# Two-layer block: stick-breaking attention, gated delta rule, cross attention, PEER experts

A Trainium2 kernel in Tile, and a series of changes to it. Each change is traced through the code, then its result is given.

The kernel keeps 256 tokens of width 1024 in `x` and passes them through mixers, cross attention and expert layers. Dense products split float32 operands into F32R high and low halves and sum three matmuls per block in PSUM, while weights arrive by DMA into `raw` and are split into `wh` and `wl`. Most activations are 4 KiB-per-partition tiles of tag `big`, which has 33 slots; small tiles come from pool `sm`, and PSUM tiles from tags `mm` and `ac` with four buffers each. Generators yield costs, by which work such as `sb_attention`, `memory_norm` and the gate product is interleaved in the code order. Data dependencies and slot releases order the engines, and ready instructions may be moved ahead of waiting ones.

## The inputs

The reference program's inputs, by name, type and shape:

~~~text
x: float32 [1, 256, 1024]
mem: float32 [1, 256, 1024]
g_mix: float32 [1, 1024]
w_in: float32 [1, 1024, 5640]
gdn_conv: float32 [1, 4, 1536]
gdn_a_log: float32 [1, 4]
gdn_dt_bias: float32 [1, 4]
gdn_norm_g: float32 [1, 128]
w_sb_up: float32 [1, 512, 1024]
w_gdn_up: float32 [1, 512, 1024]
w_mix_out: float32 [1, 1024, 1024]
g_cross: float32 [1, 1024]
g_mem: float32 [1, 1024]
w_cq: float32 [1, 1024, 1024]
w_ckv: float32 [1, 1024, 2048]
w_co: float32 [1, 1024, 1024]
g_peer: float32 [1, 1024]
w_pq: float32 [1, 1024, 2048]
peer_subkeys: float32 [1, 8, 2, 128, 128]
peer_u: float32 [1, 16384, 1024]
peer_v: float32 [1, 16384, 1024]
g_final: float32 [1024]
norm1_g_2: float32 [1, 1024]
w_in_2: float32 [1, 1024, 5136]
w_gate_up_2: float32 [1, 16, 512]
b_gate_2: float32 [1, 512]
gla_norm_g_2: float32 [1, 512]
sgu_ln_g_2: float32 [1, 512]
sgu_ln_b_2: float32 [1, 512]
sgu_w_2: float32 [1, 4, 128, 128]
sgu_b_2: float32 [1, 4, 128]
w_branch_a_2: float32 [1, 512, 1024]
w_branch_b_2: float32 [1, 512, 1024]
w_out_2: float32 [1, 1024, 1024]
norm2_g_2: float32 [1, 1024]
peer_wq_2: float32 [1, 1024, 2048]
peer_k1_2: float32 [1, 128, 128]
peer_k2_2: float32 [1, 128, 128]
peer_u_2: float32 [1, 16384, 1024]
peer_v_2: float32 [1, 16384, 1024]
final_g_2: float32 [1024]
~~~

## The kernel

This version passes the check below. Parts that the changes do not touch are left out, as marked.

~~~python
from itertools import islice
import numpy as np
import concourse.bass as bass
from concourse import mybir
F32 = mybir.dt.float32
F32R = mybir.dt.float32r
BF16 = mybir.dt.bfloat16
F16 = mybir.dt.float16
I32 = mybir.dt.int32
U32 = mybir.dt.uint32
AF = mybir.ActivationFunctionType
ALU = mybir.AluOpType
AX = mybir.AxisListType
PSUM = bass.MemoryType.PSUM
DRAM = bass.MemoryType.DRAM
T = 256
D = 1024
EPS = 1e-6
NEG = -3.0e38
SM = {}
CT = {}
MIX = set()
RUNS = [(0, 1, 16), (1, 1, 8), (2, 1, 5), (3, 1, 4), (4, 1, 3), (5, 3, 2), (8, 8, 1)]
NC = 50
ORDER = (4, 5, 6, 7, 0, 1, 2, 3, 8, 9, 10, 11)
def _cols(w):
    k, c = w.shape
    return np.ascontiguousarray(w.reshape(k // 128, 128, c // 128, 128).transpose(2, 1, 0, 3))
def _rows(w):
    k, c = w.shape
    return np.ascontiguousarray(w.reshape(k // 256, 2, 128, c).transpose(0, 2, 1, 3))
def _vec(v):
    return np.ascontiguousarray(v.reshape(-1, 128).T)
def _rep(v):
    return np.ascontiguousarray(np.broadcast_to(v.reshape(1, -1), (128, v.size)))
# ... lines 36 to 133 left out
    def __init__(self, tiles):
        self.tiles = tiles
    def __getitem__(self, k):
        return self.tiles[k // 4][:, k % 4, :]
class Blocks:
    def __init__(self, half):
        self.half = half
    def __getitem__(self, k):
        return self.half[k // 4][:, k % 4 * 128:k % 4 * 128 + 128]
def some(*gens):
    for g in gens:
        yield from g
def drain(g):
    for _ in g:
        pass
def weave(a, b):
    for _ in a:
        yield _
        v = next(b, None)
        if v is not None:
            yield v
    yield from b
# ... lines 156 to 171 left out
    def __init__(self, make):
        self.make = make
    def __getattr__(self, name):
        if name not in ("rc", "rb"):
            raise AttributeError(name)
        make, self.make = self.make, None
        make(self)
        return self.__dict__[name]
class Net:
    SPARE = 1.8, 1.2, 1.1
    CONV = 0.7
    AHEAD = 47
    UP = 1.4
    GATES = 0.5, 0.3
    def __init__(self, tc, I, out):
        self.tc, self.nc, self.I, self.out = tc, tc.nc, I, out
        self.fns, self.loaded = [], None
        self.early, self.ready = [], []
    def c(self, name, n=None):
        o, w = CT[name]
        if name in MIX:
            return self.masks[o // 1024][:, o % 1024:o % 1024 + w]
        return self.const[:, o:o + (n or w)]
    def s(self, name):
        o, w = SM[name]
        return self.small[:, o:o + w]
    def big(self, name, shape=(1024,), dt=F32):
        return self.pbig.tile([128] + list(shape), dt, tag="big", name=name)
    def bigs(self, name, n, dt=F32):
        return Vec([self.big(f"{name}{i}", (4, 256), dt) for i in range(n // 4)])
    def mm(self, name="mm"):
        return self.pps.tile([128, 512], F32, tag="mm", bufs=4, name=name)
    def ac(self, name="ac"):
        return self.pps.tile([128, 512], F32, tag="ac", bufs=4, name=name)
    def sm(self, name, n, dt=F32, bufs=1):
        return self.psm.tile([128, n], dt, tag=name, bufs=bufs, name=name)
    def split(self, hi, lo, src):
        self.nc.scalar.activation(hi, src, AF.Copy)
        self.nc.vector.tensor_tensor(lo, src, hi.bitcast(F32), ALU.subtract)
    def load(self, ap):
        raw = self.pw.tile([128, 1024], F32, tag="raw", bufs=RAW, name="raw")
        self.nc.sync.dma_start(raw, ap)
        return raw
    def weight(self, ap):
        if self.ready:
            return self.ready.pop()
        raw = self.early.pop() if self.early else self.load(ap)
        wh, wl = [], []
        for i in range(2):
            wh.append(self.pw.tile([128, 512], F32R, tag="wh", bufs=HALF, name="wh"))
            wl.append(self.pw.tile([128, 512], F32R, tag="wl", bufs=HALF, name="wl"))
            self.split(wh[i], wl[i], raw[:, 512 * i:512 * i + 512])
        return Blocks(wh), Blocks(wl)
    def mm3(self, out, pairs):
        n = 3 * len(pairs)
        i = 0
        for ah, al, bh, bl in pairs:
            for l, r in ((ah, bh), (ah, bl), (al, bh)):
                self.nc.tensor.matmul(out, l, r, start=i == 0, stop=i == n - 1)
                i += 1
    def dense(self, w, n, act, use):
        xh, xl = act
        for ct in range(n):
            wh, wl = self.weight(w[ct].rearrange("p k c -> p (k c)"))
            if ct % 2 == 0:
                ps = self.mm()
            o = ps[:, (ct % 2) * 256:(ct % 2) * 256 + 256]
            self.mm3(o, [(wh[k], wl[k], xh[k], xl[k]) for k in range(8)])
            if ct % 2 == 1 or ct == n - 1:
                use(ct // 2, ps if ct % 2 == 1 else ps[:, :256])
            yield -self.spare
    def dense_half(self, w, n, act, use):
        xh, xl = act
        for cp in range(n):
            wh, wl = self.weight(w[cp].rearrange("p a k c -> p (a k c)"))
            ps = self.mm()
            for a in range(2):
                self.mm3(ps[:, a * 256:a * 256 + 256],
                         [(wh[4 * a + k], wl[4 * a + k], xh[k], xl[k]) for k in range(4)])
            use(cp, ps)
            yield -self.spare
# ... lines 253 to 283 left out
    def spread(self, cols, n, out=None):
        nc = self.nc
        dg = self.big("dg", (8, 128))
        nc.vector.tensor_tensor(dg[:, 0:n, :], self.c("ident").unsqueeze(1).broadcast_to([128, n, 128]),
                                cols.unsqueeze(2).broadcast_to([128, n, 128]), ALU.mult)
        res = []
        for b in range(0, n, 4):
            m = min(4, n - b)
            ps = self.ac("spread")
            nc.tensor.matmul(ps[:, 0:m * 128], self.c("ones"), dg[:, b:b + m, :], start=True, stop=True)
            res.append(ps)
        return res
    def begin(self, x, g, name, stats=True):
        def make(N):
            y = N.work[:, 512:768]
            self.nc.vector.tensor_tensor(y, N.sq[:, 0:256], N.sq[:, 256:512], ALU.add)
            ss = self.ac("ss")
            for th in range(2):
                self.colsum(ss, th, 2, y[:, 128 * th:128 * th + 128])
            v = self.sm("nv", 2)
            self.nc.vector.tensor_scalar(v, ss[:, 0:2], 1.0 / D, EPS, ALU.mult, ALU.add)
            N.rc = self.sm("rc", 2, bufs=3)
            self.rsqrt(N.rc, v, name)
            self.rows(N, name)
        N = Norm(make)
        N.x, N.g, N.sq, N.stats, N.name = x, g, None, stats, name
        N.work = self.big(f"{name}w") if stats else None
        N.act = Vec([]), Vec([])
        for i in range(2):
            N.act[0].tiles.append(self.big(f"{name}h{i}", (4, 256), F32R))
            N.act[1].tiles.append(self.big(f"{name}l{i}", (4, 256), F32R))
        return N
    def feed(self, N, cp):
        self.feed_halves(N, cp)
        if N.stats:
            self.feed_squares(N, cp)
    def feed_halves(self, N, cp):
        nc, x = self.nc, N.x
        for k in (2 * cp, 2 * cp + 1):
            h, l, gk = N.act[0][k], N.act[1][k], N.g[:, k:k + 1]
            if k % 2 == 0 or N.name == "xn":
                nc.scalar.activation(h, x[k], AF.Copy, scale=gk)
            else:
                nc.vector.tensor_scalar(h, x[k], gk, None, ALU.mult)
            nc.vector.scalar_tensor_tensor(l, x[k], gk, h.bitcast(F32), ALU.mult, ALU.subtract)
    def feed_squares(self, N, cp):
        nc = self.nc
        if N.sq is None:
            N.sq = N.work[:, 0:512]
        sq = N.work[:, 512:1024] if cp else N.sq
        nc.scalar.activation(sq.rearrange("p (a t) -> p a t", a=2), N.x.pair(2 * cp), AF.Square)
        if cp:
            nc.vector.tensor_tensor(N.sq, N.sq, sq, ALU.add)
    def norm(self, x, g, name, stats=True):
        N = self.begin(x, g, name, stats)
        for cp in range(4):
            self.feed(N, cp)
        return N
    def colsum(self, ps, c, n, x):
        o, w = CT["pick"]
        self.nc.tensor.matmul(ps[:, 0:128], x, self.const[:, o + 15 - c:o + 143 - c], start=c == 0, stop=c == n - 1)
    def rows(self, N, name):
        N.rb = self.sm("rb", 256, bufs=3)
        self.nc.scalar.activation(N.rb, self.spread(N.rc, 2)[0][:, 0:256], AF.Copy)
    def copies(self, v, N, scale=1.0):
        def use(cp, ps):
            dst = v.tiles[cp // 2][:, 2 * (cp % 2):2 * (cp % 2) + 2, :]
            self.scaled(dst, ps, N, scale)
        return use
    def scaled(self, dst, ps, N, scale=1.0, n=2):
        src = ps.rearrange("p (a t) -> p a t", a=n)
        rb = N.rb.unsqueeze(1).broadcast_to([128, n, 256])
        if scale == 1.0:
            self.nc.vector.tensor_tensor(dst, src, rb, ALU.mult)
        else:
            self.nc.vector.scalar_tensor_tensor(dst, src, scale, rb, ALU.mult, ALU.mult)
    def halves(self, name, n):
        return self.bigs(f"{name}h", n, F32R), self.bigs(f"{name}l", n, F32R)
    def act(self, y, name="xn"):
        h, l = [], []
        for i, t in enumerate(y.tiles):
            h.append(self.big(f"{name}h{i}", (4, 256), F32R))
            l.append(self.big(f"{name}l{i}", (4, 256), F32R))
            for k in range(0, 4, 2):
                self.split(h[i][:, k:k + 2, :], l[i][:, k:k + 2, :], t[:, k:k + 2, :])
        return Vec(h), Vec(l)
    def tables(self, which):
        nc = self.nc
        ld = mybir.InstLoadActFuncSet(name=nc.get_next_instruction_name(), act_func_set_id=which,
                                      engine=mybir.EngineType.Activation)
        nc.scalar.add_instruction(ld)
        for i in self.fns:
            self.after(ld, i)
        self.fns, self.loaded = [], ld
    def after(self, x, y):
        self.tc.add_manual_dep(x, y.name, mybir.DependencyInfo(mybir.DependencyClass.NoSync,
                                                               mybir.DependencyReason.DATA), reason="order")
    def fn(self, *args, **kw):
        i = self.nc.scalar.activation(*args, **kw).ins
        if self.loaded is not None:
            self.after(i, self.loaded)
        self.fns.append(i)
    def sb_attention(self, qk, v, o):
        nc = self.nc
        tt = nc.vector.tensor_tensor
        W = 384
        zs, es, sps = ([self.big(n, (2, W)) for _ in range(4)] for n in ("sbz", "sbe", "sbs"))
        for h in range(8):
            r = slice(64 * (h % 2), 64 * (h % 2) + 64)
            q, k = qk[h // 2][r, :], qk[4 + h // 2][r, :]
            ps = self.ac("z")
            nc.tensor.matmul(ps[:, 0:256], k[:, 0:128], q, start=True, stop=True)
            nc.tensor.matmul(ps[:, 256:384], k[:, 128:256], q[:, 128:256], start=True, stop=True)
            tt(zs[h // 2][:, h % 2, :], ps[:, :W], self.c("mask"), ALU.add)
            yield 0.5
            if h % 2 == 1:
                nc.scalar.activation(es[h // 2], zs[h // 2], AF.Abs)
                nc.vector.tensor_scalar(sps[h // 2], zs[h // 2], 0.0, None, ALU.max)
                yield 0.5
        for e in es:
            self.fn(e, e, AF.Exp, scale=-1.0)
        for e in es:
            self.fn(e, e, AF.Ln, bias=1.0)
        yield 0.1
        for e, sp in zip(es, sps):
            tt(sp, sp, e, ALU.add)
            yield 0.9
        for h in range(8):
            sp = sps[h // 2][:, h % 2, :]
            z = zs[h // 2]
            ps = self.ac("za")
            nc.tensor.matmul(ps[:, 0:256], self.c("ninc"), sp[:, 0:256], start=True, stop=False)
            nc.tensor.matmul(ps[:, 128:256], self.c("nones"), sp[:, 256:384], start=False, stop=True)
            nc.tensor.matmul(ps[:, 256:384], self.c("ninc"), sp[:, 256:384], start=True, stop=True)
            tt(z[:, h % 2, :], z[:, h % 2, :], ps[:, :W], ALU.add)
            yield 0.5
            if h % 2 == 1:
                a = es[h // 2]
                self.fn(a, z, AF.Exp)
                po = self.ac("po")
                for g in range(2):
                    r = slice(64 * g, 64 * g + 64)
                    cs = slice(64 * (h - 1 + g), 64 * (h - 1 + g) + 64)
                    nc.tensor.matmul(po[r, 0:256], v[0][:, cs], a[:, g, 0:256], start=True, stop=False)
                    nc.tensor.matmul(po[r, 128:256], v[1][:, cs], a[:, g, 256:384], start=False, stop=True)
                self.split(o[0][h // 2], o[1][h // 2], po[:, 0:256])
                yield 0.3
    def gdn(self, pads, z, ba, out, ready):
        nc = self.nc
        tt, ts = nc.vector.tensor_tensor, nc.vector.tensor_scalar
        cw = self.s("conv")
        q, k, v = (self.bigs(n, 4) for n in ("cq", "ck", "cv"))
# ... lines 436 to 438 left out
        for ct in ORDER:
# ... lines 440 to 443 left out
            y = x[ct % 4]
            nc.scalar.activation(y, src[:, 0:256], AF.Copy, scale=cw[:, ct * 4:ct * 4 + 1])
            for j in range(1, 4):
                nc.vector.scalar_tensor_tensor(y, src[:, j:j + 256], cw[:, ct * 4 + j:ct * 4 + j + 1], y,
# ... lines 448 to 454 left out
        beta = self.sm("beta", 8).rearrange("p (h c) -> p h c", c=2)
        bf = beta.rearrange("p h c -> p (h c)")
        self.fn(beta.rearrange("p h c -> p c h"), ba[:, :, 0:4], AF.Exp, scale=-1.0)
        ts(bf, bf, 1.0, None, ALU.add)
        nc.vector.reciprocal(bf, bf)
        u = self.sm("gu", 8).rearrange("p (c h) -> p c h", h=4)
        for c in range(2):
            tt(u[:, c, :], ba[:, c, 4:8], self.s("dt_bias"), ALU.add)
        w = self.sm("gw", 8).rearrange("p (c h) -> p c h", h=4)
        nc.scalar.activation(w, u, AF.Abs)
        self.fn(w, w, AF.Exp, scale=-1.0)
        self.fn(w, w, AF.Ln, bias=1.0)
        ts(u, u, 0.0, None, ALU.max)
        tt(u, u, w, ALU.add)
        ea = self.sm("ea", 4)
# ... lines 470 to 478 left out
        ngc, egc, ekd, bg = (cols[:, 8 * i:8 * i + 8] for i in range(4))
        ts(ngc, ps[:, 0:8], -1.0, None, ALU.mult)
        self.fn(egc, ps[:, 0:8], AF.Exp)
        self.fn(ekd, ps[:, 8:16], AF.Exp)
        tt(bg, bf, egc, ALU.mult)
        yield 1.0
        bc8 = lambda x: x.unsqueeze(1).broadcast_to([128, 8, 128])
        col8 = lambda x: x.unsqueeze(2).broadcast_to([128, 8, 128])
        pk = lambda x, p: x[p // 2][:, 128 * (p % 2):128 * (p % 2) + 128]
        ss = self.ac("l2")
        for i, x in enumerate((k, q)):
            sq = self.big("l2sq", (4, 256))
            nc.scalar.activation(sq, x.tiles[0], AF.Square)
            for p in range(8):
                self.colsum(ss, i * 8 + p, 16, sq[:, p // 2, 128 * (p % 2):128 * (p % 2) + 128])
        lv = self.sm("l2v", 16)
        ts(lv, ss[:, 0:16], EPS, None, ALU.add)
        lr = self.sm("l2r", 16)
        self.rsqrt(lr, lv, "l2")
        rq = self.sm("rq", 8)
        ts(rq, lr[:, 8:16], 128.0 ** -0.5, None, ALU.mult)
        for b, rk in enumerate(self.spread(lr[:, 0:8], 8)):
            kv = k.tiles[0][:, 2 * b:2 * b + 2, :].rearrange("p k t -> p (k t)")
            tt(kv, kv, rk, ALU.mult)
# ... lines 503 to 524 left out
        A = self.big("A", (8, 128))
# ... lines 526 to 548 left out
        for s in (2, 4, 8, 16, 32):
            X = self.big("X", (8, 128))
# ... lines 551 to 602 left out
        S = None
        vn = self.big("vnew", (4, 128))
        for n in range(4):
            th, hf = n // 2, n % 2
            R = slice(64 * hf, 64 * hf + 64)
# ... lines 608 to 639 left out
            if hf == 1:
                rt = rq.rearrange("p (h c) -> p c h", c=2)[:, th, :]
                yield from self.head_out(po, th, z[:, th, :], [self.s("gdn_norm_g")] * 4, out, rt)
    def head_out(self, po, th, z, g, out, rq=None, half=False):
        nc = self.nc
        tt, ts = nc.vector.tensor_tensor, nc.vector.tensor_scalar
# ... lines 646 to 682 left out
        def use_a(cp, ps):
            i, sl = half(cp)
            d = flat(gates.tiles[i][:, sl, :])
            stt(d, d, 1.0, ps, ALU.add, ALU.mult)
        def use_b(cp, ps):
            i, sl = half(cp)
            d = flat(gates.tiles[2 + i][:, sl, :])
            stt(d, d, 1.0, ps, ALU.add, ALU.mult)
            nc.vector.tensor_tensor(d, d, flat(gates.tiles[i][:, sl, :]), ALU.add)
            hi, lo = flat(m[0].tiles[i][:, sl, :]), flat(m[1].tiles[i][:, sl, :])
            nc.scalar.activation(hi, d, AF.Copy, scale=0.5)
            stt(lo, d, 0.5, hi.bitcast(F32), ALU.mult, ALU.subtract)
# ... lines 695 to 697 left out
    def add_x(self, N):
        def use(cp, ps):
            d = self.x[:, 2 * cp:2 * cp + 2, :].rearrange("p a t -> p (a t)")
            self.nc.vector.tensor_tensor(d, d, ps, ALU.add)
            self.feed(N, cp)
        return use
    def mixer1(self):
# ... lines 705 to 707 left out
        N = self.begin(self.X, self.s("g_mix"), "xn")
# ... lines 709 to 717 left out
        def use_g(cp, ps):
            for a in range(2):
                ct = ORDER[2 * cp + a]
                nc.vector.tensor_tensor(pads[ct // 3][:, ct % 3, 3:259], ps[:, a * 256:a * 256 + 256], N.rb, ALU.mult)
                ready.add(ct)
        ba = self.sm("ba", 16).rearrange("p (c n) -> p c n", c=2)
        ready = set()
        def use_ba(cp, ps):
            y = self.big("bat", (256,))[0:8]
            nc.vector.tensor_tensor(y, ps[0:8, 0:256], N.rb[0:8], ALU.mult)
            pt = self.ac("bat")
            for th in range(2):
                nc.tensor.transpose(pt[:, th * 8:th * 8 + 8], y[:, th * 128:th * 128 + 128], self.c("ident")[0:8, 0:8])
            nc.vector.tensor_copy(ba, pt[:, 0:16].rearrange("p (c n) -> p c n", c=2))
            ready.add("ba")
        def use_z(th, ps):
            self.fn(z[:, th, :], ps, AF.Silu, scale=N.rc[:, th:th + 1])
            if th == 1:
                ready.add("z")
        dg = self.dense([I["w_g"][c] for c in ORDER], 12, xn, use_g)
        next(dg)
        nc.sync.dma_start(self.const, I["const"])
        for cp in range(4):
            self.feed_squares(N, cp)
# ... lines 742 to 745 left out
        og, osb = self.halves("og", 4), self.halves("osb", 4)
        gates = self.bigs("gate", 16)
        kv = {}
        def fill():
# ... lines 750 to 757 left out
            yield from self.dense_tok(I["w_v"], xn, lambda th, ps: nc.scalar.activation(
                vs[:, th, :], ps, AF.Copy, scale=N.rc[:, th:th + 1]))
            yield from mix(self.sb_attention(qk, [vs[:, 0, :], vs[:, 1, :]], osb),
                           some(weave(self.dense(I["w_gate"], 16, xn, self.copies(gates, N)), self.memory_norm(kv)),
# ... lines 762 to 764 left out
        N = self.begin(self.X, self.s("g_cross"), "hn")
        self.branches(gates, I["w_sbu"], osb, I["w_gdu"], og, I["w_mix"], N)
        return N, kv
    def memory_norm(self, kv):
        m = self.bigs("mem", 8)
        for i, t in enumerate(m.tiles):
            self.nc.sync.dma_start(t, self.I["memT"][:, 4 * i:4 * i + 4, :])
        N = kv["norm"] = self.begin(Rows(m), self.s("g_mem"), "mn")
        for cp in range(4):
            self.feed_halves(N, cp)
            yield 1.0
            self.feed_squares(N, cp)
            yield 0.6
    def memory(self, kv):
        nc, I, N = self.nc, self.I, kv["norm"]
        kv["k"] = kT = self.bigs("ckT", 8)
        yield from self.dense(I["w_ck"], 8, N.act, self.copies(kT, N))
        kv["v"] = v = [self.big(f"cvv{i}", (2, 512)) for i in range(2)]
        yield from self.memory_values(kv, 0)
    def memory_values(self, kv, c):
        N, v = kv["norm"], kv["v"][c]
        yield from self.dense_tok(self.I["w_cv"][c], N.act, lambda mc, ps: self.nc.scalar.activation(
            v[:, mc, :], ps, AF.Copy, scale=N.rc[:, mc:mc + 1]))
    def patterns(self):
        nc = self.nc
        self.iota2 = self.sm("iota2", 256, F16).rearrange("p (i t) -> p i t", t=2)
        nc.vector.tensor_copy(self.iota2, self.c("iota").unsqueeze(2).broadcast_to([128, 128, 2]))
        self.iota16, self.runs16 = (self.sm(n, 256, BF16).rearrange("p (a r) -> p a r", a=16)
                                    for n in ("iota16", "runs16"))
        for y, x in ((self.iota16, self.c("iota", 16)), (self.runs16, self.c("runs"))):
            nc.vector.tensor_copy(y, x.unsqueeze(2).broadcast_to([128, 16, 16]))
    def cross(self, N, kv):
        nc, I, kT, v = self.nc, self.I, kv["k"], kv["v"]
        self.patterns()
        q = self.bigs("cxq", 8)
        oo = Vec([self.big(f"coh{i}", (4, 256), F32R) for i in range(2)]), \
            Vec([self.big(f"col{i}", (4, 256), F32R) for i in range(2)])
        pT, probs = {}, {}
        def weights(h):
            ps = self.ac("cs")
            for th in range(2):
                for kk in range(2):
                    nc.tensor.matmul(ps[:, th * 256:th * 256 + 256], q[2 * h + kk][:, th * 128:th * 128 + 128],
                                     kT[2 * h + kk], start=kk == 0, stop=kk == 1)
            st = self.sm("cst", 6, bufs=2)
            nc.vector.tensor_reduce(st[:, 0:2], ps.rearrange("p (c m) -> p c m", c=2), AX.X, ALU.max)
            nc.vector.tensor_scalar(st[:, 0:2], st[:, 0:2], -1.0, None, ALU.mult)
            p = probs[h] = self.big("cp", (2, 256))
            for th in range(2):
                self.fn(p[:, th, :], ps[:, th * 256:th * 256 + 256], AF.Exp, bias=st[:, th:th + 1],
                                     accum_out=st[:, 2 + th:3 + th])
            nc.vector.reciprocal(st[:, 4:6], st[:, 2:4])
            nc.vector.tensor_tensor(p, p, st[:, 4:6].unsqueeze(2).broadcast_to([128, 2, 256]), ALU.mult)
        def turn(h):
            pt = self.ac("cpt")
            for th in range(2):
                for mc in range(2):
                    nc.tensor.transpose(pt[:, mc * 256 + th * 128:mc * 256 + th * 128 + 128],
                                        probs[h][:, th, mc * 128:mc * 128 + 128], self.c("ident"))
            pT[h] = self.big("pT", (2, 256))
            nc.scalar.activation(pT[h].rearrange("p a t -> p (a t)"), pt, AF.Copy)
        def head(h):
            po = self.ac("cpo")
            for dc in range(2):
                c0 = h * 256 + dc * 128
                for mc in range(2):
                    nc.tensor.matmul(po[:, dc * 256:dc * 256 + 256], v[c0 // 512][:, mc, c0 % 512:c0 % 512 + 128],
                                     pT[h][:, mc, :], start=mc == 0, stop=mc == 1)
            fl = lambda x: x.tiles[h // 2][:, 2 * (h % 2):2 * (h % 2) + 2, :].rearrange("p a t -> p (a t)")
            self.split(fl(oo[0]), fl(oo[1]), po)
        cq = self.copies(q, N, 1.0 / 16)
        def use(cp, ps):
            cq(cp, ps)
            if cp:
                turn(cp - 1)
            weights(cp)
            if 0 < cp < 3:
                head(cp - 1)
# ... lines 843 to 849 left out
        N = self.begin(self.X, self.s("g_peer"), "pn")
        drain(self.dense(I["w_co"], 8, oo, self.add_x(N)))
        return N
    def peer(self, N, g, wpq, sub, shared, u, v, gelu, final):
        nc = self.nc
        tt, ts = nc.vector.tensor_tensor, nc.vector.tensor_scalar
        self.spare = self.SPARE[1]
        xn = Vec([self.big(f"pxh{i}", (4, 256), F32R) for i in range(2)]), \
            Vec([self.big(f"pxl{i}", (4, 256), F32R) for i in range(2)])
        subs = [self.big(f"sub{i}") for i in range(1 if shared else 2)]
        for i, t in enumerate(subs):
            w = min(1024, sub.shape[1])
            nc.sync.dma_start(t[:, :w], sub[:, 1024 * i:1024 * i + w])
        if shared:
            key = lambda h, p: subs[0][:, p * 128:p * 128 + 128]
        else:
            key = lambda h, p: subs[h // 4][:, (h % 4 * 2 + p) * 128:(h % 4 * 2 + p) * 128 + 128]
        st = {(hq, th): self.big(f"S{hq}{th}", (8, 128)) for hq in range(2) for th in range(2)}
        work = [self.big(f"work{i}") for i in range(2)]
        last = []
        def use_q(h, ps):
            qf = self.big("pq", (512,))
            nc.scalar.activation(qf, ps, AF.Copy)
            scores()
            last.append((h, qf))
        def scores():
            if not last:
                return
            h, qf = last.pop()
            for th in range(2):
                pz = self.ac("psc")
                for p in range(2):
                    nc.tensor.matmul(pz[:, p * 128:p * 128 + 128], qf[:, p * 256 + th * 128:p * 256 + th * 128 + 128],
                                     key(h, p), start=True, stop=True)
                nc.scalar.activation(st[h // 4, th][:, 2 * (h % 4):2 * (h % 4) + 2, :],
                                     pz[:, 0:256].rearrange("p (a n) -> p a n", a=2), AF.Copy,
                                     scale=N.rc[:, th:th + 1])
        sel2 = self.big("sel", (2, 3, 128))
        sel = [sel2[:, th] for th in range(2)]
        ids = self.sm("ids", 512, F16).rearrange("p (b c t) -> p b c t", c=2, t=2)
        gate = self.sm("gate", 512, F16).rearrange("p (c t) -> p c t", c=2)
        iota = self.c("iota")
        def route(hq, th):
            S = st[hq, th]
            tv = self.sm("tv", 128).rearrange("p (h q r) -> p h q r", h=4, q=2)
            ti = self.sm("ti", 128, U32).rearrange("p (h q r) -> p h q r", h=4, q=2)
            for a in range(8):
                h, p = a // 2, a % 2
                scr = self.sm("scr", 128, bufs=2)
                v0, v1 = tv[:, h, p, 0:8], tv[:, h, p, 8:16]
                nc.vector.max(v0, S[:, a, :])
                nc.vector.max_index(ti[:, h, p, 0:8], v0, S[:, a, :])
                nc.vector.match_replace(scr, v0, S[:, a, :], NEG)
                nc.vector.max(v1, scr)
                nc.vector.max_index(ti[:, h, p, 8:16], v1, scr)
                yield 1.1
            tf = self.sm("tf", 128).rearrange("p (h q r) -> p h q r", h=4, q=2)
# ... lines 907 to 909 left out
            for a, na, nb in RUNS:
                d = cand[:, :, off:off + na * nb].rearrange("p h (a b) -> p h a b", a=na)
                x = tv[:, :, 0, a:a + na].unsqueeze(3).broadcast_to([128, 4, na, nb])
                y = tv[:, :, 1, 0:nb].unsqueeze(2).broadcast_to([128, 4, na, nb])
                if na == 1:
                    d, x, y = d[:, :, 0, :], x[:, :, 0, :], y[:, :, 0, :]
# ... lines 916 to 919 left out
            w, dw = (self.sm(n, 64).rearrange("p (h a) -> p h a", h=4) for n in ("rw", "rdw"))
            nc.vector.scalar_tensor_tensor(w, tf[:, :, 0, :], 64.0, self.c("runs").unsqueeze(1).broadcast_to([128, 4, 16]),
                                           ALU.mult, ALU.add)
            nc.vector.tensor_copy(dw[:, :, 0:1], w[:, :, 0:1])
            tt(dw[:, :, 1:16], w[:, :, 1:16], w[:, :, 0:15], ALU.subtract)
            yield 1.4
            bv = self.sm("bv", 64).rearrange("p (h r) -> p h r", h=4)
            bp = self.sm("bp", 64, U32).rearrange("p (h r) -> p h r", h=4)
            for h in range(4):
                scr = self.sm("scr2", NC, bufs=2)
                nc.vector.max(bv[:, h, 0:8], cand[:, h, :])
                nc.vector.max_index(bp[:, h, 0:8], bv[:, h, 0:8], cand[:, h, :])
                nc.vector.match_replace(scr, bv[:, h, 0:8], cand[:, h, :], NEG)
                nc.vector.max(bv[:, h, 8:16], scr)
                nc.vector.max_index(bp[:, h, 8:16], bv[:, h, 8:16], scr)
                yield 0.7
            sl = slice(64 * hq, 64 * hq + 64)
            tt(sel[th][:, 2, sl].rearrange("p (h r) -> p h r", h=4), bv, bv[:, :, 0:1].broadcast_to([128, 4, 16]),
               ALU.subtract)
            bf = self.sm("bf", 64, BF16).rearrange("p (h r) -> p h r", h=4)
            nc.vector.tensor_copy(bf, bp)
            prod = work[0].rearrange("p (h a r) -> p h a r", h=4, a=16)
            half = work[1].bitcast(BF16)
            hot, low = (half[:, 1024 * i:1024 * i + 1024].rearrange("p (h a r) -> p h a r", h=4, a=16)
                        for i in range(2))
            over = lambda x: x.unsqueeze(2).broadcast_to([128, 4, 16, 16])
            each = lambda x: x.unsqueeze(3).broadcast_to([128, 4, 16, 16])
            tt(hot, over(bf), self.runs16.unsqueeze(1).broadcast_to([128, 4, 16, 16]), ALU.is_ge)
            yield 0.8
            tt(prod, hot, each(dw), ALU.mult)
            yield 1.1
            ex = self.sm("ex", 64)
# ... lines 952 to 955 left out
            nc.vector.tensor_copy(ei[:, 0:64], ex)
            ts(ei[:, 64:128], ei[:, 0:64], 63, None, ALU.bitwise_and)
            ts(ei[:, 0:64], ei[:, 0:64], 6, None, ALU.arith_shift_right)
            nc.vector.tensor_copy(sel[th][:, 0, sl], ei[:, 0:64])
            tt(bf, bp, ei[:, 64:128].rearrange("p (h r) -> p h r", h=4), ALU.subtract)
            tt(hot, over(bf), self.iota16.unsqueeze(1).broadcast_to([128, 4, 16, 16]), ALU.is_equal)
            yield 1.0
            tt(low, hot, each(tf[:, :, 1, :]), ALU.mult)
            yield 1.1
            for n in (8, 4, 2):
                tt(low[:, :, 0:n, :], low[:, :, 0:n, :], low[:, :, n:2 * n, :], ALU.add)
            tt(sel[th][:, 1, sl].rearrange("p (h r) -> p h r", h=4), low[:, :, 0, :], low[:, :, 1, :], ALU.add)
            yield 0.8
            if hq == 1:
                gt = sel[th][:, 2, :]
                nc.scalar.activation(gt, gt, AF.Exp)
                gt = gt.rearrange("p (h r) -> p h r", h=8)
                z = self.sm("gz", 8)
                nc.vector.tensor_reduce(z, gt, AX.X, ALU.add)
                nc.vector.reciprocal(z, z)
                tt(gt, gt, z.unsqueeze(2).broadcast_to([128, 8, 16]), ALU.mult)
                pt = self.ac("pid")
                for c in range(3):
                    nc.tensor.transpose(pt[:, c * 128:c * 128 + 128], sel[th][:, c, :], self.c("ident"))
                nc.vector.tensor_copy(ids[:, 64 * th:64 * th + 64].rearrange("p b c t -> p c b t"),
                                      pt[:, 0:256].rearrange("p (c b t) -> p c b t", c=2, t=2))
                rest = self.sm("scr", 128, bufs=2)
                nc.scalar.activation(rest, pt[:, 256:384], AF.Copy, scale=GATE)
                part = [gate[:, c, th * 128:th * 128 + 128] for c in range(2)]
                nc.vector.tensor_copy(part[0], rest)
                tt(part[1], rest, part[0], ALU.subtract)
                yield 1.0
        gd = self.pdram.tile([16, 128, 128, 16], F32, tag="gd", name="gd")
        def gates():
            spare = self.big("hots").bitcast(F16).rearrange("p (n b i t) -> p n b i t", n=2, b=4, t=2)
            for t0 in range(0, T, 8):
                if t0 % 16 == 0:
                    gs = [st[t0 // 16 % 2, i].rearrange("p a t -> p (a t)").rearrange("p (i t) -> p i t", t=16)
                          for i in range(2)]
                hot = work[t0 // 8 % 2].bitcast(F16).rearrange("p (b c i t) -> p b c i t", b=4, c=2, t=2)
                part = [hot[:, :, 1], spare[:, t0 // 8 % 2]]
                tt(hot.rearrange("p b c i t -> p (b c) i t"), self.iota2.unsqueeze(1).broadcast_to([128, 8, 128, 2]),
                   ids[:, t0 // 2:t0 // 2 + 4].rearrange("p b c t -> p (b c) t").unsqueeze(2).broadcast_to(
                       [128, 8, 128, 2]), ALU.is_equal)
                yield self.GATES[0]
                yield self.GATES[0]
                for c in (1, 0):
                    tt(part[c], hot[:, :, 1], gate[:, c, t0:t0 + 8].rearrange("p (b t) -> p b t", t=2).unsqueeze(
                        2).broadcast_to([128, 4, 128, 2]), ALU.mult)
                for q in range(2):
                    pg = self.ac("pg")
                    for t in range(4):
                        b, e = 2 * q + t // 2, t % 2
                        for c in range(2):
                            nc.tensor.matmul(pg[:, t * 128:t * 128 + 128], part[c][:, b, :, e], hot[:, b, 0, :, e],
                                             start=c == 0, stop=c == 1)
                    pv = pg.rearrange("p (t i) -> p i t", t=4)
                    s0 = t0 % 16 + 4 * q
                    for i in range(2):
                        nc.scalar.activation(gs[i][:, :, s0:s0 + 4], pv[:, 64 * i:64 * i + 64, :], AF.Copy,
                                             scale=1 / GATE)
                    yield self.GATES[1]
                if t0 % 16 == 8:
                    for i in range(2):
                        nc.sync.dma_start(gd[t0 // 16, :, 64 * i:64 * i + 64, :], gs[i])
        hs = {}
        def up():
            for i0 in range(0, 128, 2):
                if i0 % 4 == 0:
                    hs[i0 // 4] = self.big("hid", (4, 256))
                ps = self.mm("ph")
                for a in range(2):
                    wh, wl = self.weight(u[i0 + a].rearrange("p k c -> p (k c)"))
                    self.mm3(ps[:, a * 256:a * 256 + 256],
                             [(wh[k], wl[k], xn[0][k], xn[1][k]) for k in range(8)])
                    if a == 1:
                        self.fn(hs[i0 // 4][:, i0 % 4:i0 % 4 + 2, :].rearrange("p a t -> p (a t)"), ps,
                                             gelu)
                    yield -self.UP
        dq = self.dense(wpq, 16, N.act, use_q)
        def normalized():
            for k in range(8):
                gk = g[:, k:k + 1]
                y = self.sm("pny", 256, bufs=2)
                nc.vector.scalar_tensor_tensor(y, self.X[k], gk, N.rb, ALU.mult, ALU.mult)
                self.split(xn[0][k], xn[1][k], y)
                yield 0.7
        gt = {}
        ops = {}
        def fetch(i0):
            for th in range(2):
                gt[i0, th] = self.big("gt", (8, 8, 16))
                nc.sync.dma_start(gt[i0, th], gd[8 * th:8 * th + 8, :, i0:i0 + 8, :].rearrange("g j i t -> j g i t"))
        def prep(i0):
            h = hs[i0 // 4]
# ... lines 1051 to 1058 left out
            for i in range(0, 4, 2):
                self.split(ah[:, i:i + 2, :], al[:, i:i + 2, :], h[:, i:i + 2, :])
                yield
        def chain():
# ... lines 1063 to 1080 left out
        def tokens():
            nc.sync.dma_start(gf, final)
            for th in range(2):
                for k in range(8):
                    nc.tensor.matmul(acc[th][k // 4][:, k % 4 * 128:k % 4 * 128 + 128],
                                     self.X[k][:, 128 * th:128 * th + 128], self.c("ident"), start=False, stop=False)
                    if k % 4 == 3:
                        yield
# ... lines 1089 to 1114 left out
    def between(self, acc, gf):
# ... lines 1116 to 1140 left out
        N = self.norm(self.X, gg, "xn", stats=False)
# ... lines 1142 to 1154 left out
        R = Norm(None)
        R.rc = r1
        self.rows(R, "b1")
        def later(first):
            for k in range(8):
                i = nc.vector.scalar_tensor_tensor(self.X[k], self.X[k], self.s("g_final")[:, k:k + 1], R.rb,
                                                   ALU.mult, ALU.mult)
                self.after(i.ins, first)
# ... lines 1163 to 1185 left out
    def mixer2(self, N):
# ... lines 1187 to 1208 left out
        def use_qm(cp, ps):
            if cp == 0:
                nc.scalar.activation(rbq, N.rb, AF.Copy, scale=128.0 ** -0.5)
            for th in range(2):
                src = ps.rearrange("p (a t f c) -> p a t f c", a=2, t=2, f=2)[:, :, th]
                rb = rbq.rearrange("p (t f c) -> p t f c", t=2, f=2)[:, th].unsqueeze(1).broadcast_to([128, 2, 2, 64])
                tt(qm[th][:, 2 * cp:2 * cp + 2, 0:4:3, :], src, rb, ALU.mult)
# ... lines 1216 to 1223 left out
        G = AF.Gelu_apprx_tanh
# ... lines 1225 to 1250 left out
        def gla():
            tt(ks, ks, e, ALU.mult)
            yield 1.1
            S = None
            for n in range(4):
                th, hf = n // 2, n % 2
                R = slice(64 * hf, 64 * hf + 64)
# ... lines 1258 to 1313 left out
            def use_r(th, ps):
                self.fn(rh[:, th, :], ps, AF.Tanh, scale=rc[:, th:th + 1])
                nc.scalar.activation(rt[:, th, :], ps, AF.Copy, scale=N.rc[:, th:th + 1])
                nc.vector.scalar_tensor_tensor(rt[:, th, :], rh[:, th, :], 1.0, rt[:, th, :], ALU.add, ALU.mult)
                if th == 1:
                    ready.append("r")
# ... lines 1320 to 1329 left out
        N = self.begin(self.X, self.s("norm2_g_2"), "pn")
        self.branches(gates, I["w2_ba"], ya, I["w2_bb"], self.act(yb, "yb"), I["w2_out"], N)
        return N
    def run(self):
        tc, nc, I = self.tc, self.nc, self.I
        from contextlib import ExitStack
        with ExitStack() as es:
            keep = es.enter_context(tc.tile_pool(name="keep", bufs=1))
            self.pw = es.enter_context(tc.tile_pool(name="w", bufs=2))
            self.psm = es.enter_context(tc.tile_pool(name="sm", bufs=1))
            self.pbig = es.enter_context(tc.tile_pool(name="big", bufs=NBIG))
            self.pps = es.enter_context(tc.tile_pool(name="ps", bufs=4, space=PSUM))
            self.pdram = es.enter_context(tc.tile_pool(name="dr", bufs=2, space=DRAM))
            self.x = keep.tile([128, 8, 256], F32, name="x")
            self.small = keep.tile([128, I["small"].shape[1]], F32, name="small")
            self.const = keep.tile([128, I["const"].shape[1]], F32, name="const")
# ... lines 1346 to 1357 left out
            N = self.cross(N, kv)
            final = [I["gfin"][i:i + 1, :].broadcast_to([128, 1024]) for i in range(2)]
            N = self.between(*self.peer(N, self.s("g_peer"), I["w_pq"], I["sub1"], False, I["u1"], I["v1"], AF.Gelu,
                                        final[0]))
            N = self.mixer2(N)
# ... lines 1363 to 1365 left out
    def __init__(self, x):
        self.x = x
    def __getitem__(self, k):
        return self.x[k] if isinstance(self.x, Vec) else self.x[:, k, :]
    def pair(self, k):
        return self.x.tiles[k // 4][:, k % 4:k % 4 + 2, :] if isinstance(self.x, Vec) else self.x[:, k:k + 2, :]
NBIG = 33
RAW, HALF = 4, 7
WAIT = 14
GATE = 32768.0
EXP_TANH, EXP_LN, GELU_TANH, SILU = 0, 6, 11, 18
def kernel(**inputs):
# ... lines 1378 to 1382 left out
    I = {n: nc.dram_tensor(f"in_{n}_dram", a.shape, mybir.dt.from_np(a.dtype), kind="ExternalInput").ap()
         for n, a in arrays.items()}
    out = nc.dram_tensor("out_0_dram", (T, D), F32, kind="ExternalOutput").ap()
# ... lines 1386 to 1390 left out
~~~

## The check

Each version is built for the chip and then run in the instruction-level simulator with its race detector on. The run must end, and the outputs must be finite and agree with the reference within bounds. A version can fail by a data race (a PSUM bank conflict among them), a semaphore race, a deadlock, NaN or inf, wrong values, a read of memory that it has not written, or a refusal by the build. The simulator fills memory that was never written with NaN and refuses most reads of bytes that still belong to an earlier tile. Tile gives a tile its slot at its first write; tiles of one tag take their slots in the order in which the code first writes them, while other ready work may be reordered; a deadlock over slots is found when the kernel is built.

## Change 1, to the kernel above

~~~diff
--- before.py
+++ after.py
@@ -787,8 +787,8 @@
             v[:, mc, :], ps, AF.Copy, scale=N.rc[:, mc:mc + 1]))
     def patterns(self):
         nc = self.nc
-        self.iota2 = self.sm("iota2", 256, F16).rearrange("p (i t) -> p i t", t=2)
-        nc.vector.tensor_copy(self.iota2, self.c("iota").unsqueeze(2).broadcast_to([128, 128, 2]))
+        self.iota1 = self.sm("iota1", 128, F16)
+        nc.vector.tensor_copy(self.iota1, self.c("iota"))
         self.iota16, self.runs16 = (self.sm(n, 256, BF16).rearrange("p (a r) -> p a r", a=16)
                                     for n in ("iota16", "runs16"))
         for y, x in ((self.iota16, self.c("iota", 16)), (self.runs16, self.c("runs"))):
@@ -886,8 +886,8 @@
                                      scale=N.rc[:, th:th + 1])
         sel2 = self.big("sel", (2, 3, 128))
         sel = [sel2[:, th] for th in range(2)]
-        ids = self.sm("ids", 512, F16).rearrange("p (b c t) -> p b c t", c=2, t=2)
-        gate = self.sm("gate", 512, F16).rearrange("p (c t) -> p c t", c=2)
+        ids = self.sm("ids", 512).rearrange("p (c t) -> p c t", c=2)
+        gate = self.sm("gate", 512).rearrange("p (c t) -> p c t", c=2)
         iota = self.c("iota")
         def route(hq, th):
             S = st[hq, th]
@@ -936,7 +936,7 @@
             sl = slice(64 * hq, 64 * hq + 64)
             tt(sel[th][:, 2, sl].rearrange("p (h r) -> p h r", h=4), bv, bv[:, :, 0:1].broadcast_to([128, 4, 16]),
                ALU.subtract)
-            bf = self.sm("bf", 64, BF16).rearrange("p (h r) -> p h r", h=4)
+            bf = self.sm("bf", 128, BF16)[:, 0:64].rearrange("p (h r) -> p h r", h=4)
             nc.vector.tensor_copy(bf, bp)
             prod = work[0].rearrange("p (h a r) -> p h a r", h=4, a=16)
             half = work[1].bitcast(BF16)
@@ -977,47 +977,48 @@
                 pt = self.ac("pid")
                 for c in range(3):
                     nc.tensor.transpose(pt[:, c * 128:c * 128 + 128], sel[th][:, c, :], self.c("ident"))
-                nc.vector.tensor_copy(ids[:, 64 * th:64 * th + 64].rearrange("p b c t -> p c b t"),
-                                      pt[:, 0:256].rearrange("p (c b t) -> p c b t", c=2, t=2))
-                rest = self.sm("scr", 128, bufs=2)
-                nc.scalar.activation(rest, pt[:, 256:384], AF.Copy, scale=GATE)
+                nc.vector.tensor_copy(ids[:, :, 128 * th:128 * th + 128],
+                                      pt[:, 0:256].rearrange("p (c t) -> p c t", c=2))
                 part = [gate[:, c, th * 128:th * 128 + 128] for c in range(2)]
-                nc.vector.tensor_copy(part[0], rest)
-                tt(part[1], rest, part[0], ALU.subtract)
+                nc.scalar.activation(part[0], pt[:, 256:384], AF.Copy, scale=GATE)
+                first = self.sm("bf", 128, F16)
+                nc.vector.tensor_copy(first, part[0])
+                tt(part[1], part[0], first, ALU.subtract)
                 yield 1.0
         gd = self.pdram.tile([16, 128, 128, 16], F32, tag="gd", name="gd")
         def gates():
-            spare = self.big("hots").bitcast(F16).rearrange("p (n b i t) -> p n b i t", n=2, b=4, t=2)
-            for t0 in range(0, T, 8):
-                if t0 % 16 == 0:
-                    gs = [st[t0 // 16 % 2, i].rearrange("p a t -> p (a t)").rearrange("p (i t) -> p i t", t=16)
-                          for i in range(2)]
-                hot = work[t0 // 8 % 2].bitcast(F16).rearrange("p (b c i t) -> p b c i t", b=4, c=2, t=2)
-                part = [hot[:, :, 1], spare[:, t0 // 8 % 2]]
-                tt(hot.rearrange("p b c i t -> p (b c) i t"), self.iota2.unsqueeze(1).broadcast_to([128, 8, 128, 2]),
-                   ids[:, t0 // 2:t0 // 2 + 4].rearrange("p b c t -> p (b c) t").unsqueeze(2).broadcast_to(
-                       [128, 8, 128, 2]), ALU.is_equal)
-                yield self.GATES[0]
-                yield self.GATES[0]
-                for c in (1, 0):
-                    tt(part[c], hot[:, :, 1], gate[:, c, t0:t0 + 8].rearrange("p (b t) -> p b t", t=2).unsqueeze(
-                        2).broadcast_to([128, 4, 128, 2]), ALU.mult)
-                for q in range(2):
+            spare = self.big("hots").bitcast(F16).rearrange("p (n t i) -> p n t i", n=2, t=8)
+            for t0 in range(0, T, 16):
+                gs = [st[t0 // 16 % 2, i].rearrange("p a t -> p (a t)").rearrange("p (i t) -> p i t", t=16)
+                      for i in range(2)]
+                hots = []
+                for n in range(2):
+                    hot = work[n].bitcast(F16).rearrange("p (t c i) -> p t c i", t=8, c=2)
+                    for t in range(8):
+                        one, first, rest = hot[:, t, 0], hot[:, t, 1], spare[:, n, t]
+                        s1, s2, g1, g2 = (x[:, c, t0 + 8 * n + t:t0 + 8 * n + t + 1]
+                                          for x, c in ((ids, 0), (ids, 1), (gate, 0), (gate, 1)))
+                        ts(one, self.iota1, s1, None, ALU.is_equal)
+                        ts(first, self.iota1, s2, g1, ALU.is_equal, ALU.mult)
+                        ts(rest, self.iota1, s2, g2, ALU.is_equal, ALU.mult)
+                        hots.append((one, first, rest))
+                        if t % 4 == 3:
+                            yield self.GATES[0]
+                    yield self.GATES[1]
+                for q in range(4):
                     pg = self.ac("pg")
                     for t in range(4):
-                        b, e = 2 * q + t // 2, t % 2
-                        for c in range(2):
-                            nc.tensor.matmul(pg[:, t * 128:t * 128 + 128], part[c][:, b, :, e], hot[:, b, 0, :, e],
-                                             start=c == 0, stop=c == 1)
+                        one, first, rest = hots[4 * q + t]
+                        for c, x in enumerate((first, rest)):
+                            nc.tensor.matmul(pg[:, t * 128:t * 128 + 128], x, one, start=c == 0, stop=c == 1)
                     pv = pg.rearrange("p (t i) -> p i t", t=4)
-                    s0 = t0 % 16 + 4 * q
                     for i in range(2):
-                        nc.scalar.activation(gs[i][:, :, s0:s0 + 4], pv[:, 64 * i:64 * i + 64, :], AF.Copy,
+                        nc.scalar.activation(gs[i][:, :, 4 * q:4 * q + 4], pv[:, 64 * i:64 * i + 64, :], AF.Copy,
                                              scale=1 / GATE)
+                for _ in range(2):
                     yield self.GATES[1]
-                if t0 % 16 == 8:
-                    for i in range(2):
-                        nc.sync.dma_start(gd[t0 // 16, :, 64 * i:64 * i + 64, :], gs[i])
+                for i in range(2):
+                    nc.sync.dma_start(gd[t0 // 16, :, 64 * i:64 * i + 64, :], gs[i])
         hs = {}
         def up():
             for i0 in range(0, 128, 2):
~~~

The change builds the one-hot factors in `gates` token by token with `ts` from per-partition scalars, keeps `ids` and `gate` in float32, handles sixteen tokens a pass, and gives `first` the tag of `bf`. Two things are to be checked: whether every read of a `bf` tile precedes the write of `first` into its slot, and whether the float16 factors built from `gate` sum to the scaled gate.

Each `route` writes its `bf` tile with `nc.vector.tensor_copy(bf, bp)`, rewrites it with `tt(bf, bp, ...)`, and reads it through `over(bf)` in the `ALU.is_ge` and `ALU.is_equal` lines. `first = self.sm("bf", 128, F16)` stands later in the same generator, under `if hq == 1:`. The tag has one slot, and both shapes are 256 bytes per partition. No access of `bf` needs `first`, so the slot passes on after the `ALU.is_equal` read. A following `bf` waits for `tt(part[1], part[0], first, ALU.subtract)`.

`part[0]` is the float32 gate times 32768. A gate is at most 1, being divided by its head's sum, so float16 holds it. `first` is its float16 rounding and `part[1]` the float32 remainder. In `gates`, multiplying a 0/1 match by `g1` into a float16 tile makes that same rounding, and `g2` gives the remainder, itself rounded to float16. Two matmuls per token add them, and `scale=1 / GATE` undoes the factor. `iota1` holds 0 to 127 exactly, and `s2`, `g1` and `g2` are all float32, the shared scalar dtype that the Trainium skill's "VectorE: DVE Perf Modes" requires.

Verdict: it passes the check.

Result: the version passed the check.

## Change 2, on top of change 1

~~~diff
--- before.py
+++ after.py
@@ -936,7 +936,7 @@
             sl = slice(64 * hq, 64 * hq + 64)
             tt(sel[th][:, 2, sl].rearrange("p (h r) -> p h r", h=4), bv, bv[:, :, 0:1].broadcast_to([128, 4, 16]),
                ALU.subtract)
-            bf = self.sm("bf", 128, BF16)[:, 0:64].rearrange("p (h r) -> p h r", h=4)
+            bf = self.sm("bf", 64, BF16).rearrange("p (h r) -> p h r", h=4)
             nc.vector.tensor_copy(bf, bp)
             prod = work[0].rearrange("p (h a r) -> p h a r", h=4, a=16)
             half = work[1].bitcast(BF16)
~~~

The change allocates `bf` in `route` as 64 BF16 columns instead of a slice of 128, while `first` keeps 128 F16 columns under the same tag. Two things are to be checked: whether the one slot of tag `bf` is large enough for both tile shapes, and whether `first` is written only after the last read of the `bf` tile before it.

`bf` is now 64 BF16 columns, 128 bytes per partition, and `first` is 128 F16 columns, 256 bytes. Both come from `self.sm("bf", ...)` with one buffer, and tiles of one tag share a slot sized to the largest of them. The slot is therefore 256 bytes: `first` fills it and `bf` uses half. `over(bf)` views the tile as 4 by 16 columns, all 64 of which `nc.vector.tensor_copy(bf, bp)` and later `tt(bf, bp, ...)` write, so no read reaches the other half.

In `route` the accesses of `bf` are that copy, the `ALU.is_ge` read, the rewrite, and the `ALU.is_equal` read. All four stand before `if hq == 1:`. The first write of `first` is `nc.vector.tensor_copy(first, part[0])`, below it. The slot is released when all four accesses are done, and none of them depends on `first`, so the wait ends. That copy fills all 128 columns before `tt(part[1], part[0], first, ALU.subtract)` reads them, and the next `bf` waits for this read.

Verdict: it passes the check.

Result: the version passed the check.

## Change 3, to the kernel above

~~~diff
--- before.py
+++ after.py
@@ -387,7 +387,12 @@
         nc = self.nc
         tt = nc.vector.tensor_tensor
         W = 384
-        zs, es, sps = ([self.big(n, (2, W)) for _ in range(4)] for n in ("sbz", "sbe", "sbs"))
+        zs, es, sps = ([self.big(n, (2, W), dt) for _ in range(4)]
+                       for n, dt in (("sbz", F32), ("sbe", F32), ("sbs", F32R)))
+        pats = self.sm("pats", 256, F32R)
+        ninc, nones = pats[:, 0:128], pats[:, 128:256]
+        nc.scalar.activation(ninc, self.c("ninc"), AF.Copy)
+        nc.scalar.activation(nones, self.c("nones"), AF.Copy)
         for h in range(8):
             r = slice(64 * (h % 2), 64 * (h % 2) + 64)
             q, k = qk[h // 2][r, :], qk[4 + h // 2][r, :]
@@ -398,27 +403,33 @@
             yield 0.5
             if h % 2 == 1:
                 nc.scalar.activation(es[h // 2], zs[h // 2], AF.Abs)
-                nc.vector.tensor_scalar(sps[h // 2], zs[h // 2], 0.0, None, ALU.max)
-                yield 0.5
         for e in es:
             self.fn(e, e, AF.Exp, scale=-1.0)
         for e in es:
             self.fn(e, e, AF.Ln, bias=1.0)
         yield 0.1
-        for e, sp in zip(es, sps):
-            tt(sp, sp, e, ALU.add)
+        for i in range(4):
+            z, a = zs[i], es[i]
+            nc.vector.scalar_tensor_tensor(a, z, 0.0, a, ALU.max, ALU.add)
             yield 0.9
-        for h in range(8):
-            sp = sps[h // 2][:, h % 2, :]
-            z = zs[h // 2]
-            ps = self.ac("za")
-            nc.tensor.matmul(ps[:, 0:256], self.c("ninc"), sp[:, 0:256], start=True, stop=False)
-            nc.tensor.matmul(ps[:, 128:256], self.c("nones"), sp[:, 256:384], start=False, stop=True)
-            nc.tensor.matmul(ps[:, 256:384], self.c("ninc"), sp[:, 256:384], start=True, stop=True)
-            tt(z[:, h % 2, :], z[:, h % 2, :], ps[:, :W], ALU.add)
-            yield 0.5
+            sp = self.big("sbh", (2, W), F32R), self.big("sbl", (2, W), F32R)
+            self.split(*sp, a)
+            yield 0.9
+            pz, pe = self.ac("za"), self.ac("ze")
+            pz2 = pz.rearrange("p (g t) -> p g t", g=2)
+            pe2 = pe[:, 0:256].rearrange("p (g t) -> p g t", g=2)
+            for n, x in enumerate(sp):
+                nc.tensor.matmul(pz2, ninc, x[:, :, 0:256], start=n == 0, stop=False)
+            for n, x in enumerate(sp):
+                nc.tensor.matmul(pz2[:, :, 128:256], nones, x[:, :, 256:384], start=False, stop=n == 1)
+            for n, x in enumerate(sp):
+                nc.tensor.matmul(pe2, ninc, x[:, :, 256:384], start=n == 0, stop=n == 1)
+            tt(z[:, :, 0:256], z[:, :, 0:256], pz2, ALU.add)
+            tt(z[:, :, 256:384], z[:, :, 256:384], pe2, ALU.add)
+            yield 1.0
+            h = 2 * i + 1
             if h % 2 == 1:
-                a = es[h // 2]
+                a = e
                 self.fn(a, z, AF.Exp)
                 po = self.ac("po")
                 for g in range(2):
~~~

The change forms the softplus in `es` with one `scalar_tensor_tensor`, splits it into F32R tiles `sbh` and `sbl`, and runs the `za` and `ze` matmuls per head pair. Two things are to be checked: whether the tile named by `a = e` is pair `i`'s own, with no unread value of another pair, and whether `sbh` and `sbl` always find slots of tag `big`.

The line `for e in es:` before the Ln activations leaves `e` bound to its last value, `es[3]`. The new loop binds `z, a = zs[i], es[i]` and never `e`, so `a = e` names `es[3]` in all four trips. In trip 0, `self.fn(a, z, AF.Exp)` puts pair 0's weights into `es[3]`, and that pair's `po` matmuls read them there properly. But `es[3]` held ln(1 + exp(-|z|)) of pair 3, which only trip 3 reads. Trips 1 and 2 overwrite it again. In trip 3, `nc.vector.scalar_tensor_tensor(a, z, 0.0, a, ALU.max, ALU.add)` therefore adds max(z, 0) to pair 2's attention weights.

Slots are no trouble: `sps` is never written and takes none. `zs` and `es` take eight, where the kernel above takes twelve with `sps`. `sbh` and `sbl` are first written after those eight, two per pair, and are freed by that pair's own `pe2` matmuls, which need no later pair's `sbh` or `sbl`.

Every access of `es[3]` is ordered by its dependencies, so nothing races. Pair 3's sums in `pz2` and `pe2` are built on a false softplus, and heads 6 and 7 reach `o` with wrong values.

Verdict: it gives wrong values.

Result: the version gave wrong values.

~~~text
output 0 (1, 256, 1024): relative error 4.960e-01 (under 2e-2 is asked for); farthest at (0, 12, 116): 0.25456392765045166 for 3.7594966888427734
~~~
